# A change to a kernel

A Trainium2 kernel in raw Bass. Each change is traced through the code before it is run; then its result is given, and at the end why.

## The inputs

From the reference program:

~~~python
D_MODEL = 1024
BATCH = 1
SEQ = 512
DEPTH = 1
DEC_BATCH = 8
DEC_SEQ = 1
PAST_LEN = 4096
PAGE_SIZE = 128
CHUNK = 128
A_HEADS = 8
A_HEAD_DIM = D_MODEL // A_HEADS
A_WIDTH = A_HEADS * A_HEAD_DIM
B_HEAD_DIM = 64
B_HEADS = D_MODEL // B_HEAD_DIM
B_WIDTH = B_HEADS * B_HEAD_DIM
W_LORA = 64
A_LORA = 64
G_LORA = 128
SHIFT_WIDTH = 3 * B_WIDTH + W_LORA + A_LORA + G_LORA
OFF_U = 0
OFF_V = A_WIDTH
OFF_SHIFT = 2 * A_WIDTH
OFF_GATE_A = OFF_SHIFT + SHIFT_WIDTH
OFF_GATE_B = OFF_GATE_A + D_MODEL
IN_COLS = OFF_GATE_B + D_MODEL
N_GROUPS = 4
EXPERTS_PER_GROUP = 8
N_EXPERTS = N_GROUPS * EXPERTS_PER_GROUP
TOP_K = 2
D_EXPERT = 256
RMS_EPS = 1e-6
LN_EPS = 1e-5
GN_EPS = 64e-5
kernel_name = 'hybrid_sgu_rwkv7_hmoe_step'
~~~

The reference program's inputs, by name, type and shape:

~~~text
x_prompt: float32 [1, 512, 1024]
x_sample: float32 [8, 1, 1024]
state_wkv: float32 [1, 8, 16, 64, 64]
state_shift: float32 [1, 8, 3328]
norm_mix_w: float32 [1, 1024]
w_in: float32 [1, 1024, 7424]
sgu_ln_w: float32 [1, 8, 128]
sgu_ln_b: float32 [1, 8, 128]
sgu_w_s: float32 [1, 8, 128, 128]
sgu_b: float32 [1, 8, 128]
rwkv_mu: float32 [1, 3328]
w_lora_up: float32 [1, 64, 1024]
w_bias: float32 [1, 1024]
a_lora_up: float32 [1, 64, 1024]
a_bias: float32 [1, 1024]
g_lora_up: float32 [1, 128, 1024]
k_k: float32 [1, 1024]
k_a: float32 [1, 1024]
r_k: float32 [1, 16, 64]
lnx_w: float32 [1, 16, 64]
lnx_b: float32 [1, 16, 64]
proj_a: float32 [1, 1024, 1024]
proj_b: float32 [1, 1024, 1024]
w_out: float32 [1, 1024, 1024]
norm_ffn_w: float32 [1, 1024]
router_group: float32 [1, 1024, 4]
router_group_bias: float32 [1, 4]
router_expert: float32 [1, 1024, 32]
router_expert_bias: float32 [1, 32]
moe_w_gate: float32 [1, 32, 1024, 256]
moe_w_up: float32 [1, 32, 1024, 256]
moe_w_down: float32 [1, 32, 256, 1024]
norm_final_w: float32 [1024]
~~~

## The kernel

This version passes the check below. Parts that the changes do not touch are left out, as marked.

~~~python
import math
from collections import namedtuple
from contextlib import ExitStack
import concourse.bass as bass
from concourse import mybir
F32 = mybir.dt.float32
I32 = mybir.dt.int32
ALU = mybir.AluOpType
ACT = mybir.ActivationFunctionType
AX = mybir.AxisListType
P = 128
D = 1024
NK = D // P
TP = 512
TS = 8
T = TP + TS
TH = T // 2
NT = TP // P
# ... lines 19 to 31 left out
NE = 32
# ... lines 33 to 36 left out
SLOTS = 7
SPARE = 26 % SLOTS
DOWNS = 8
SPARE_D = NE % DOWNS
EXTRA = 2 * T // CAP
DECAY = -math.exp(-0.5)
RMS_EPS, LN_EPS, GN_EPS = 1e-6, 1e-5, 64e-5
# ... lines 44 to 51 left out
GATES_AHEAD = [("gate", 0), ("gate", 1)] + [(kind, n + 2 * (kind == "gate")) for n in range(NP - 2) for kind in ("branch", "gate")] \
    + [("branch", NP - 2), ("branch", NP - 1)]
class Steps:
    def __init__(self, eng, sem, base=0):
        self.eng, self.sem, self.n, self.base = eng, sem, 0, base
    def did(self, ins):
        ins.then_inc(self.sem, 1)
        self.n += 1
# ... lines 60 to 63 left out
def rsqrt(eng, step, y, x, t):
    bits = y.bitcast(I32)
    step.did(eng.tensor_scalar(bits, x.bitcast(I32), -0.5, float(0x5f3759df), ALU.mult, ALU.add))
    step.wait()
    for _ in range(3):
        step.did(eng.tensor_tensor(t, y, y, ALU.mult))
        step.wait()
        step.did(eng.scalar_tensor_tensor(out=t, in0=t, scalar=-0.5, in1=x, op0=ALU.mult, op1=ALU.mult))
        step.wait()
        step.did(eng.scalar_tensor_tensor(out=y, in0=t, scalar=1.5, in1=y, op0=ALU.add, op1=ALU.mult))
        step.wait()
# ... lines 75 to 79 left out
    start, rows = VEC[name]
# ... lines 81 to 83 left out
    def sem(name):
        sems.append(nc.alloc_semaphore(name))
        return sems[-1]
# ... lines 87 to 95 left out
        step.did(eng.affine_select(out=view, in_=view, compare_op=op, fill=fill, base=base,
                                   pattern=pattern, channel_multiplier=cm))
# ... lines 98 to 110 left out
    for half in range(2):
        rows = m.causal[HD * half:HD * (half + 1), :]
# ... lines 113 to 123 left out
    for half in range(2):
# ... lines 125 to 132 left out
    step.did(eng.scalar_tensor_tensor(out=out, in0=diff[:, :], scalar=mu, in1=cols[:, 1:T + 1],
                                      op0=ALU.mult, op1=ALU.add))
# ... lines 135 to 138 left out
    first = m.cum[own, pair, 0:CH]
# ... lines 140 to 175 left out
    def do(ins):
        step.did(ins)
        step.wait()
# ... lines 179 to 187 left out
def product(eng, bank, w, x, first=True, last=True):
# ... lines 189 to 194 left out
def rkv_blocks(m, w, s):
    low, high = w[:, s % SETS, 0:NK // 2, :], w[:, s % SETS, NK // 2:NK, :]
    half = NK // 2 * P
# ... lines 198 to 208 left out
def phase_inputs(nc, m, a):
    ctx, sb, ps, sem = open_phase(nc)
    with ctx:
        w = sb("rk_w", [P, SETS, NK, 2 * P])
        lw = m.sv[:, :, :].rearrange("p n c -> p (n c)")[:, 0:2 * P].rearrange("p (e c) -> p e c", e=2)
        cols = [[sb(f"rk_cols{n}{e}", [P, T + 1]) for e in range(2)] for n in range(2)]
        before = [sb(f"rk_before{e}", [P, T]) for e in range(2)]
# ... lines 216 to 223 left out
        rstd = sb("x_rstd", [P, NT + 1])
        half = sb("x_half", [P, NT + 1])
        x_tile = [m.wide[1][0:P, j * D:(j + 1) * D] for j in range(NT)] + [m.wide[2][0:TS, 0:D]]
        sq = m.wide[2][:, D:2 * D]
        rows = m.k_flat[:, 0:P]
# ... lines 229 to 256 left out
        s_pi, s_ex, s_norm_used, s_first = (sem("f_" + n) for n in ("pi", "ex", "norm_used", "first"))
# ... lines 258 to 340 left out
        def _(eng):
            def turn_x(at, j):
# ... lines 343 to 347 left out
                for h in range(2):
                    if at >= 2:
                        eng.wait_ge(s_xe, 2 * (at - 2) + h + 1)
                    for k in range(4):
                        kk = 4 * h + k
# ... lines 353 to 447 left out
        def _(eng):
# ... lines 449 to 495 left out
            def decays(p):
                eng.wait_ge(s_tw, p + 1)
                out = at_pair(m.cum, p).rearrange("p (c t) -> p c t", t=CH + 1)[:, :, 1:CH + 1]
                eng.activation(out, tw[:, 0:TP].rearrange("p (c t) -> p c t", t=CH), ACT.Identity, scale=DECAY / 2,
                               bias=decay[:, 0:1]).then_inc(s_decay, 1)
                eng.activation(m.lw_sample[:, p, :], tw[:, TP:T], ACT.Identity, scale=DECAY / 2, bias=decay[:, 0:1])\
                   .then_inc(s_decay, 1)
            def rate(p):
                eng.wait_ge(s_za_read, p + 1)
                eng.activation(at_pair(m.k, p), ta[p % 2][:, :], ACT.Identity, scale=m.half_bias[:, 2, p:p + 1],
                               bias=key[:, 2, p:p + 1]).then_inc(s_rate, 1)
# ... lines 507 to 521 left out
            def shifted(s, e):
                c = at_row(s % 3, s // 3 * 2 + e)
                mu, src = vec(m, "rwkv_mu")[:, c:c + 1], cols[s % 2][e]
# ... lines 525 to 571 left out
        def _(eng):
            def root(first, last):
                at = slice(first, last)
                eng.wait_ge(s_sq, last)
                eng.tensor_scalar(ms[:, at], ms[:, at], 1.0 / D, RMS_EPS, ALU.mult, ALU.add).then_inc(s_ms, 1)
                eng.wait_ge(s_ms, 2 if first else 1)
                rsqrt(eng, Steps(eng, s_rstd, RSQRT_STEPS if first else 0), rstd[:, at], ms[:, at], half[:, at])
            def columns(at, j):
                n = P if j < NT else TS
                for h in range(2):
                    eng.wait_ge(s_xt, 2 * at + h + 1)
                    w = vec(m, "norm_mix_w")[:, 4 * h:4 * h + 4].unsqueeze(2).to_broadcast([P, 4, n])
                    src = psx[2 * (at % 2) + h][:, 0:4 * n].rearrange("p (k t) -> p k t", t=n)
# ... lines 585 to 696 left out
            def scaled(p):
                eng.wait_ge(s_rn, p + 1)
                eng.scalar_tensor_tensor(out=at_pair(m.kk, p), in0=at_pair(m.kk, p), scalar=key[:, 0, p:p + 1],
                                         in1=at_pair(m.bonus, p), op0=ALU.mult, op1=ALU.mult)
                eng.scalar_tensor_tensor(out=at_pair(m.br, p), in0=at_pair(m.br, p), scalar=key[:, 1, p:p + 1],
                                         in1=at_pair(m.bonus, p), op0=ALU.mult, op1=ALU.mult).then_inc(s_norm_used, 1)
# ... lines 703 to 767 left out
def phase_chunks(nc, m, a):
    ctx, sb, ps, sem = open_phase(nc)
    with ctx:
# ... lines 771 to 782 left out
        bank = [[m.psv[:, 0], m.psv[:, 1], ps("ck_b02", [P, 512]), ps("ck_b03", [P, 512])],
                [ps(f"ck_b1{n}", [P, 512]) for n in range(4)]]
        s_step, s_zero, s_px, s_pi, s_ar, s_bk, s_fin, s_sto, s_out = \
# ... lines 786 to 801 left out
        def b64(ap, at=0):
# ... lines 803 to 972 left out
        def _(eng):
# ... lines 974 to 990 left out
            for c in range(NC):
# ... lines 992 to 994 left out
                for g in range(G):
                    if c:
                        eng.wait_ge(s_st[g], c)
                        eng.wait_ge(s_y[g], c)
                        eng.activation(wv[lo, grp(g), 0, :], st[lo, grp(g), :], ACT.Copy).then_inc(s_s0[g], 1)
                for g in range(G):
                    eng.wait_ge(s_tk[g], c + 1)
                    eng.activation(bkt[:, grp(g), :], b4(bank[g][2]), ACT.Copy).then_inc(s_bkt[g], 1)
                eng.wait_ge(s_tb[1], c + 1)
                eng.activation(wv[hi, grp(1), 0, :], b64(bank[1][3])[hi], ACT.Copy).then_inc(s_v_e[1], 1)
                eng.activation(wv[lo, grp(1), 1, :], b64(bank[1][3])[lo], ACT.Copy).then_inc(s_v_e[1], 1)
                for lv in range(NL):
                    if lv < NL - 1:
                        for g in range(G):
                            eng.wait_ge(s_z[g], c * (NL - 1) + lv + 1)
                            eng.activation(Z[:, grp(g), :], b64(bank[g][2]), ACT.Copy).then_inc(s_z_e[g], 1)
                    if lv == 2:
                        for g in range(G):
                            eng.wait_ge(s_rhs[g], c + 1)
                            eng.activation(rh[:, grp(g), :], b64(bank[g][0]), ACT.Copy).then_inc(s_rh_e[g], 1)
                    for g in range(G):
                        eng.wait_ge(s_x[g], c * NL + lv + 1)
                        eng.activation(X[:, grp(g), :], b64(bank[g][3]), ACT.Copy).then_inc(s_x_e[g], 1)
                    if lv == 0 and c + 1 < NC:
                        exponentials(c + 1)
                    if lv == 3:
                        for g in range(G):
                            eng.wait_ge(s_ry[g], c + 1)
                            eng.activation(m.r[:, grp(g), tokens(c)], b64(bank[g][0], GP * HD), ACT.Copy).then_inc(s_rh_e[g], 1)
                for g in range(G):
                    eng.wait_ge(s_u[g], c + 1)
                    eng.activation(wv[lo, grp(g), 0, :], b64(bank[g][2])[lo], ACT.Copy).then_inc(s_u_e[g], 1)
            for g in range(G):
                eng.wait_ge(s_fin, g + 1)
                eng.activation(sto[:, grp(g), :], b4(bank[g][2])[0:HD], ACT.Copy).then_inc(s_sto, 1)
# ... lines 1030 to 1142 left out
        def _(eng):
# ... lines 1144 to 1146 left out
            eng.dma_start(a["new_shift_prompt"][0, 0].rearrange("(c p) -> c p", p=P), sh[0:NSH, 0, :]).then_inc(s_out, 16)
            eng.dma_start(a["new_shift_sample"][0, 0:2].rearrange("t (c p) -> (t c) p", p=P), sh[NSH:3 * NSH, 0, :]).then_inc(s_out, 16)
            for n in range(1, 3):
                eng.dma_start(a["new_shift_sample"][0, 3 * n - 1:3 * n + 2].rearrange("t (c p) -> (t c) p", p=P), sh[:, n, :])\
                   .then_inc(s_out, 16)
# ... lines 1152 to 1154 left out
            eng.wait_ge(s_out, 64)
def phase_gating(nc, m, a):
    ctx, sb, ps, sem = open_phase(nc)
    with ctx:
# ... lines 1159 to 1168 left out
        rstd = sb("uv_rstd", [P, NT + 1])
# ... lines 1170 to 1180 left out
        kept = ps("uv_kept", [P, 512])
        (s_row, s_bias, s_xf, s_gv, s_gu, s_t, s_t1, s_sum, s_mv, s_ln, s_rs, s_vn, s_sp, s_ya, s_step, s_zero, s_eps, s_cv,
         s_ws, s_piece, s_pool) = \
            (sem("u_" + n) for n in ("row", "bias", "xf", "gv", "gu", "t", "t1", "sum", "mv", "ln", "rs", "vn", "sp", "ya", "step",
# ... lines 1185 to 1197 left out
        def _(eng):
            for t, src in ((lnw, a["sgu_ln_w"]), (lnb, a["sgu_ln_b"])):
                eng.dma_start(t[:, :], row(src)).then_inc(s_row, 16)
# ... lines 1201 to 1290 left out
        def _(eng):
            def root(h):
                eng.wait_ge(s_eps, 1)
                eng.wait_ge(s_mv, h + 1)
                eng.activation(lnv[:, :], mv[:, :, 1], ACT.Ln, bias=eps[:, 0:1]).then_inc(s_ln, 1)
                eng.wait_ge(s_ln, h + 1)
                eng.activation(rstd[:, :], lnv[:, :], ACT.Exp, scale=-0.5).then_inc(s_rs, 1)
            for h in range(NP + 1):
# ... lines 1299 to 1302 left out
                eng.activation(tile_a(h)[:, late], bank_x[:, 0:TH], ACT.Copy).then_inc(s_t1, 1)
# ... lines 1304 to 1314 left out
            def do(ins):
                step.did(ins)
                step.wait()
# ... lines 1318 to 1427 left out
def load_set(eng, m, a, i):
    kind, pair = GATES_AHEAD[i]
    stage_b, proj = pair >= NP // 2, kind == "branch"
    src = (a["proj_b"] if stage_b else a["proj_a"]) if proj else a["w_in"]
    first = (0 if proj else OFF_GB if stage_b else OFF_GA) + pair % (NP // 2) * 2 * P
    eng.dma_start(m.w_set[:, i % SETS], w_cols(src, slice(first, first + 2 * P))).then_inc(m.s_set[i % SETS], 16)
def phase_merge(nc, m, a):
    ctx, sb, ps, sem = open_phase(nc)
    with ctx:
        og = sb("mg_og", [P, 3, T])
        ogs = sb("mg_ogs", [P, NP, TS])
        sq = sb("mg_sq", [P, TP])
# ... lines 1440 to 1451 left out
        (s_t1, s_sum, s_xg, s_xp, s_g, s_mul, s_mg, s_ws, s_m, s_yc, s_sq, s_v, s_var, s_l, s_og, s_ogs, s_ln, s_rs,
         s_yb, s_step, s_rows) = \
            (sem("m_" + n) for n in ("t1", "sum", "xg", "xp", "g", "mul", "mg", "ws", "m", "yc", "sq", "v", "var", "l",
# ... lines 1455 to 1457 left out
        y_sample = m.r[:, :, TP:T]
# ... lines 1459 to 1479 left out
        def _(eng):
            eng.dma_start(m.gf[:, :], a["norm_ffn_w"].partition_broadcast(P).rearrange("p l d -> p (l d)")).then_inc(m.s_rt, 16)
            for name, cols in (("group", slice(0, NG)), ("expert", slice(NG, NG + NE))):
                eng.dma_start(m.rt[:, :, cols], a["router_" + name][0].rearrange("(k p) c -> p k c", p=P)).then_inc(m.s_rt, 16)
# ... lines 1484 to 1501 left out
        def _(eng):
# ... lines 1503 to 1515 left out
            def variance(p):
# ... lines 1517 to 1519 left out
                eng.matmul(psn[1][:, :], m.headones[:, :], sq[:, :], start=True, stop=True).then_inc(s_v, 1)
# ... lines 1521 to 1524 left out
            def sample_mean():
                eng.wait_ge(s_ysr, 1)
                eng.matmul(by_pair(means), m.headones[:, :], y_sample, start=True, stop=True).then_inc(s_ms, 1)
# ... lines 1528 to 1531 left out
            for i in range(1, n_sets):
# ... lines 1533 to 1536 left out
                if i > 1:
# ... lines 1538 to 1545 left out
                    if i == 2:
                        eng.wait_ge(s_rows, 2)
                    if i == NP + 2:
                        eng.wait_ge(s_rows, 6)
# ... lines 1550 to 1559 left out
                if i == 2:
                    eng.wait_ge(s_rows, 3)
                if i == NP + 2:
                    eng.wait_ge(s_rows, 7)
# ... lines 1564 to 1576 left out
                if i == 2:
                    eng.wait_ge(s_rows, 4)
                if i == NP + 2:
                    eng.wait_ge(s_rows, 8)
# ... lines 1581 to 1589 left out
        def _(eng):
            def inverse_root(p):
# ... lines 1592 to 1597 left out
                eng.activation(var[:, p % 2, :], var[:, p % 2, :], ACT.Exp, scale=-0.5).then_inc(s_rs, 1)
                if p == 2:
                    eng.wait_ge(s_lns, 1)
                    eng.activation(vars_[:, :, :], vars_[:, :, :], ACT.Exp, scale=-0.5).then_inc(s_rss, 1)
            for i in range(1, n_sets):
# ... lines 1603 to 1610 left out
                eng.activation(dst[:, 0, late], bank_x[:, 0:TH], ACT.Copy).then_inc(s_t1, 1)
                if p < NP:
# ... lines 1613 to 1615 left out
                    eng.activation(sq[:, :], m.r[:, p, 0:TP], ACT.Square).then_inc(s_sq, 1)
                if 1 <= p < NP:
                    inverse_root(p - 1)
                if p < NP:
# ... lines 1620 to 1622 left out
                    eng.activation(split(og[:, p % 3, :]), halves(psl), ACT.Copy).then_inc(s_og, 1)
                    eng.wait_ge(s_og, p + 1)
                    eng.activation(ogs[:, p, :], og[:, p % 3, TP:T], ACT.Copy).then_inc(s_ogs, 1)
                if p == NP - 1:
                    inverse_root(p)
                if p == 1:
                    eng.wait_ge(s_ycs, 1)
                    eng.activation(sqs[:, :, :], y_sample, ACT.Square).then_inc(s_sqs, 1)
                if kind == "gate":
                    eng.wait_ge(m.s_prod, 7 * i - 4)
                    eng.activation(dst[:, 0, early], bank_x[:, 0:TH], ACT.Sigmoid).then_inc(s_xg, 1)
                    eng.wait_ge(s_sum, 5 * i - 1)
                    eng.activation(dst[:, 0, late], dst[:, 0, late], ACT.Sigmoid).then_inc(s_g, 1)
                    eng.wait_ge(s_sum, 5 * i)
                    eng.activation(dst[:, 1, :], dst[:, 1, :], ACT.Sigmoid).then_inc(s_g, 1)
        @block.vector
        def _(eng):
            step = Steps(eng, s_step)
            def do(ins):
                step.did(ins)
                step.wait()
# ... lines 1644 to 1653 left out
            def scaled(p):
                y = m.r[:, p, 0:TP]
                eng.wait_ge(s_rs, p + 1)
                step.did(eng.scalar_tensor_tensor(out=y, in0=y, scalar=math.sqrt(HD), in1=var[:, p % 2, :],
                                                  op0=ALU.mult, op1=ALU.mult))
# ... lines 1659 to 1692 left out
            def first_sum(x):
                eng.tensor_tensor(x.s1, x.a21, x.a22, ALU.add).then_inc(s_rows, 1)
            def second_sum(x, done):
                eng.wait_ge(s_rows, done + 1)
                eng.tensor_tensor(x.s2, x.s1, x.a11, ALU.subtract).then_inc(s_rows, 1)
            def third_sum(x, done):
                eng.wait_ge(s_rows, done + 2)
                eng.tensor_tensor(x.s3, x.a11, x.a21, ALU.subtract).then_inc(s_rows, 1)
            def fourth_sum(x, done):
                eng.wait_ge(s_rows, done + 2)
                eng.tensor_tensor(x.s4, x.a12, x.s2, ALU.subtract).then_inc(s_rows, 1)
            def u2(i):
                dst = tiles_of(i)
                eng.wait_ge(s_t1, i)
                eng.wait_ge(m.s_prod, 7 * i - 5)
                eng.tensor_tensor(dst[:, 1, early], bank_y[:, 0:TH], dst[:, 0, late], ALU.add).then_inc(s_sum, 1)
            def u3(i):
                dst = tiles_of(i)
                eng.wait_ge(m.s_prod, 7 * i - 3)
                eng.tensor_tensor(dst[:, 1, late], bank_y[:, 0:TH], dst[:, 0, late], ALU.add).then_inc(s_sum, 1)
            def c22(i):
                dst = tiles_of(i)
                eng.wait_ge(m.s_prod, 7 * i - 2)
                eng.wait_ge(s_sum, 5 * i - 3)
                eng.tensor_tensor(dst[:, 1, late], bank_w[:, 0:TH], dst[:, 1, late], ALU.add).then_inc(s_sum, 1)
            def c21(i):
                dst = tiles_of(i)
                eng.wait_ge(m.s_prod, 7 * i - 1)
                eng.tensor_tensor(dst[:, 0, late], bank_y[:, 0:TH], dst[:, 0, late], ALU.add).then_inc(s_sum, 1)
            def c12(i):
                dst = tiles_of(i)
                eng.wait_ge(m.s_prod, 7 * i)
                eng.wait_ge(s_sum, 5 * i - 4)
                eng.tensor_tensor(dst[:, 1, early], bank_w[:, 0:TH], dst[:, 1, early], ALU.add).then_inc(s_sum, 1)
            def c11(i):
                q, dst = GATES_AHEAD[i][1], tiles_of(i)
# ... lines 1729 to 1731 left out
                eng.tensor_tensor(dst[:, 0, early], bank_x[:, 0:TH], g[:, q % 3, 0, early], ALU.mult).then_inc(s_xp, 1)
            def weighted(i):
                q, dst = GATES_AHEAD[i][1], tiles_of(i)
# ... lines 1735 to 1738 left out
                eng.tensor_tensor(dst[:, 1, :], dst[:, 1, :], g[:, q % 3, 1, :], ALU.mult).then_inc(s_mul, 1)
            def merged(i):
                q, dst = GATES_AHEAD[i][1], tiles_of(i)
                if q >= NP // 2:
# ... lines 1743 to 1746 left out
                    eng.tensor_tensor(m.mg[:, at:at + 2, :], dst[:, :, :], m.mg[:, at:at + 2, :], ALU.add).then_inc(s_mg, 1)
            for i in range(1, n_sets):
# ... lines 1749 to 1779 left out
                if 1 <= p < NP:
                    scaled(p - 1)
# ... lines 1782 to 1806 left out
        def _(eng):
            state_update(eng, m, Steps(eng, s_state), NP - 1)
            for i in range(2, n_sets):
                eng.wait_ge(m.s_set[i % SETS], 16 * (i // SETS) + 16)
# ... lines 1811 to 1819 stand in the diff
def load_down(eng, m, a, x, expert):
    eng.dma_start(m.wd[x][:, :, :], a["moe_w_down"][0, bass.ds(expert, 1)].rearrange("a (k p) c -> p (a k) c", p=P))\
       .then_inc(m.s_down[x], 16)
# ... lines 1823 to 1826 left out
def phase_tail(nc, m, a):
    ctx, sb, ps, sem = open_phase(nc)
    NTT = NT + 1
    NL = NG + NE
    with ctx:
        w_hi = m.w_hi
# ... lines 1833 to 1838 left out
        rstd = sb("tl_rstd", [P, NTT])
        half = sb("tl_half", [P, NTT])
# ... lines 1841 to 1844 left out
        nth = sb("ro_nth", [P, EXTRA])
# ... lines 1846 to 1871 left out
        lists_in = sb("ro_lists_in", [P, 4 * NTT * NE])
        picked = sb("ro_picked", [P, 2, P])
# ... lines 1874 to 1879 stand in the diff
        psC = ps("tl_psC", [P, 2, 512])
        psr, psl = psC[:, 0, :], psC[:, 1, :]
        pso = (psA, psB)
        psg = (psA[:, 0, :], psA[:, 1, :])
        psd = (psB[:, 0, :], psB[:, 1, :])
# ... lines 1885 to 1891 left out
        w_parts = (m.w_out_lo, w_hi[:, :].rearrange("p (k c) -> p k c", c=D))
# ... lines 1893 to 1907 left out
        as_slot = lambda flat: flat.rearrange("p (n k f) -> p n k f", n=2, f=DE)
        m.wgu += [as_slot(m.w_lo[:, :]), as_slot(m.mg_flat[:, 0:2 * NK * DE]), as_slot(w_hi[:, :])]
        m.wd += [x2w[:, 0:2, :], x2w[:, 2:4, :], xnT_all[:, :].rearrange("p (k c) -> p k c", c=D), m.wd_last]
# ... lines 1911 to 1919 stand in the diff
        s_keep = [sem(f"o_keep{j}") for j in range(NTT)]
        (s_w, s_o, s_os, s_lo, s_x2, s_sq, s_ms, s_xn, s_t1, s_t2, s_ts, s_te, s_te2, s_tes, s_r, s_lg, s_rts, s_zero,
         s_step) = (sem("o_" + n) for n in ("w", "o", "os", "lo", "x2", "sq", "ms", "xn", "t1", "t2", "ts", "te", "te2",
# ... lines 1923 to 1927 left out
        s_y = [sem(f"e_y{n}") for n in range(2)]
        (s_list, s_list_x, s_t, s_xgT, s_gu, s_sg, s_h, s_ht, s_hte, s_down, s_yo, s_now, s_gate, s_gu_free, s_d_free) = \
# ... lines 1930 to 1944 stand in the diff
        def passes(eng):
            eng.wait_ge(s_passes, 1)
            return eng.value_load(m.passes[0:1, 0:1], min_val=1, max_val=EXTRA)
        @code.sync
        def _(eng):
# ... lines 1950 to 1952 left out
            for x in range(4):
                load_gate_up(eng, m, a, x, x)
# ... lines 1955 to 1962 left out
            load_gate_up(eng, m, a, 4, 4)
            eng.wait_ge(s_o, NT)
            load_gate_up(eng, m, a, 5, 5)
            load_gate_up(eng, m, a, 6, 6)
# ... lines 1967 to 1970 left out
                eng.wait_ge(s_keep[j], 16)
            eng.wait_ge(s_xn, NTT)
# ... lines 1973 to 1979 stand in the diff
            n = passes(eng)
# ... lines 1981 to 1987 stand in the diff
            eng.wait_ge(s_down, 30)
# ... lines 1989 to 1995 stand in the diff
            eng.dma_start(fys[0:TS, :, :], rows[TP:T]).then_inc(s_fy[NT], 16)
            for j in range(NT):
                eng.dma_start(fy[j // 2][:, j % 2, :, :], rows[j * P:(j + 1) * P]).then_inc(s_fy[j], 16)
# ... lines 1999 to 2007 stand in the diff
            eng.iota(pr[:, :], [[-1, NE]], base=NE, channel_multiplier=0, allow_small_or_imprecise_dtypes=True).then_inc(s_io, 1)
            eng.iota(nth[:, :], [[1, EXTRA]], base=0, channel_multiplier=0, allow_small_or_imprecise_dtypes=True).then_inc(s_io, 1)
# ... lines 2010 to 2014 left out
            for t in (oh, rk, top, logits, member, pg):
                eng.memset(t[tuple([slice(None)] * len(t.shape))], 0.0).then_inc(s_io, 1)
# ... lines 2017 to 2024 left out
            def scatter_block(k):
                eng.wait_ge(s_yo, k + 1)
# ... lines 2027 to 2047 left out
            with eng.Fori(0, n) as q:
# ... lines 2049 to 2054 left out
                eng.wait_ge(s_yo, q + (NE + 1))
# ... lines 2056 to 2059 left out
        def _(eng):
# ... lines 2061 to 2178 left out
            count_tile(3).then_inc(s_tot, 1)
            def turn(at):
                for kk in range(NK):
# ... lines 2182 to 2192 stand in the diff
                last.then_inc(s_gu, 1)
            def turn_h(out):
                eng.transpose(psh[:, 0:P], sg[:, out, :], m.ident[:, :]).then_inc(s_ht, 1)
            def down(x, out):
                for kk in range(DE // P):
                    for h, rows in enumerate(halves_of):
                        last = eng.matmul(psd[out][rows, :], hT[:, out, kk, :], m.wd[x][:, kk, h * 512:(h + 1) * 512],
                                          start=(kk == 0), stop=(kk == DE // P - 1))
# ... lines 2201 to 2206 left out
            def down_block(k):
                eng.wait_ge(s_hte, k + 1)
                eng.wait_ge(m.s_down[k % DOWNS], 16 * (k // DOWNS + 1))
                if k >= 2:
                    eng.wait_ge(s_yo, k - 1)
                down(k % DOWNS, k % 2)
            eng.wait_ge(s_te, NT)
            eng.wait_ge(s_te2, NT)
            for k in range(NE):
# ... lines 2216 to 2222 stand in the diff
                    down_block(k - 1)
                eng.wait_ge(s_h, k + 1)
                if k:
# ... lines 2226 to 2229 left out
                if k == 4:
                    eng.wait_ge(s_over, 1)
                    for j in range(NTT):
                        for c in range(2):
                            for rows in halves_of:
                                last = eng.matmul(psl[rows, 320:320 + 2 * EXTRA], at_slot_x[0:size[j], c, at[j], :],
                                                  at_list_x[0:size[j], c, at[j], :],
                                                  start=False, stop=False, skip_group_check=True)
                    last.then_inc(s_listed_x, 1)
            down_block(NE - 1)
# ... lines 2240 to 2246 stand in the diff
                eng.wait_ge(s_hte, q + (NE + 1))
                eng.wait_ge(m.s_down[SPARE_D], q * 16 + (NE // DOWNS + 1) * 16)
                eng.wait_ge(s_yo, q + NE)
# ... lines 2250 to 2252 left out
            def kept(ps2, j):
                for h in range(2):
                    eng.matmul(ps2[:, h, :], m.ident[:, :], fx[:, j, h * 512:(h + 1) * 512], start=True, stop=False,
                               skip_group_check=True)
            def combined(ps2, j):
# ... lines 2258 to 2272 stand in the diff
            def square(j):
                n, i = size[j], nth_of[j]
                eng.wait_ge(s_x2, i)
                if i > 1:
                    eng.wait_ge(s_sq, i - 1)
                eng.activation(square_out[j][0:n, :], x2(j), ACT.Square, accum_out=ms[0:n, i - 1:i]).then_inc(s_sq, 1)
            def store(j):
                n, i = size[j], nth_of[j]
# ... lines 2281 to 2283 left out
            def evacuate(j, half, s_from, s_to):
                eng.wait_ge(s_from, j + 1)
                if j >= 2:
                    eng.wait_ge(s_r, j - 1)
                eng.activation(xnT[:, j % 2, 4 * half:4 * half + 4, :], psT[:, half, :].rearrange("p (k t) -> p k t", t=P),
                               ACT.Copy).then_inc(s_to, 1)
# ... lines 2290 to 2308 left out
            def rows(at, src=psT):
                eng.activation(xgT[:, at, 0:4, :], src[:, 0, :].rearrange("p (k s) -> p k s", s=P), ACT.Copy).then_inc(s_xgT, 1)
            eng.wait_ge(s_t, 1)
            eng.wait_ge(s_tok[0], 16)
            rows(0, psA)
# ... lines 2314 to 2317 left out
            eng.activation(warm[:, :], ms[:, 0:1], ACT.Silu)
            def silu(out, scale):
                eng.activation(sg[:, out, :], psg[out][:, 0:P], ACT.Silu, scale=scale).then_inc(s_sg, 1)
            def hidden(out):
                eng.activation(hT[:, out, :, :], psh[:, 0:P].rearrange("p (k s) -> p k s", s=CAP), ACT.Copy).then_inc(s_hte, 1)
# ... lines 2323 to 2335 left out
            with eng.Fori(0, n) as q:
                eng.wait_ge(s_now, q * 2 + 1)
                eng.wait_ge(s_gu, q + (NE + 1))
                silu(0, rs_now[:, 0:1])
                eng.sem_inc(s_gu_free, 1)
                eng.wait_ge(s_ht, q + (NE + 1))
# ... lines 2342 to 2364 stand in the diff
            def do(ins):
# ... lines 2366 to 2371 stand in the diff
                if j < NT:
                    eng.wait_ge(s_o, j + 1)
                    row = x2w[:, j, :].rearrange("p (h c) -> p h c", h=2)
# ... lines 2375 to 2384 left out
            def stats(first, last):
                cols = slice(first, last)
                eng.wait_ge(s_sq, last)
                do(eng.tensor_scalar(ms[:, cols], ms[:, cols], 1.0 / D, RMS_EPS, ALU.mult, ALU.add))
                rsqrt(eng, step, rstd[:, cols], ms[:, cols], half[:, cols])
            def weighted(j):
                n = size[j]
                eng.wait_ge(s_x2, nth_of[j])
                eng.tensor_tensor(xn[0:n, j, :].rearrange("s (k p) -> s p k", p=P), x2(j).rearrange("s (p k) -> s p k", k=NK),
                                  gf[0:n, :].rearrange("s (p k) -> s p k", k=NK), ALU.mult).then_inc(s_xn, 1)
            def choose(group):
                first, count = at[group[0]], len(group)
                here = slice(first, first + count)
                lg = logits[:, here, :]
                for j in group:
                    n = size[j]
                    eng.scalar_tensor_tensor(out=logits[0:n, at[j], :], in0=psr[0:n, j * NL:(j + 1) * NL],
                                             scalar=rstd[0:n, at[j]:at[j] + 1], in1=m.rb[0:n, :], op0=ALU.mult, op1=ALU.add)\
                       .then_inc(s_lg, 1)
                step.wait()
                eng.wait_ge(s_lg, first + count)
                w32, b4, b32, most = trial[:, 0:count, :], q4[:, 0:count, :], marks[:, 0:count, :], mx[:, 0:count]
# ... lines 2407 to 2433 left out
            def place(first, last):
                count = last - first
# ... lines 2436 to 2448 left out
            def pick(first, last):
# ... lines 2450 to 2452 left out
                for i in range(first, last, 2):
                    count = min(2, last - i)
# ... lines 2455 to 2459 left out
            def turned(at, src=psT):
                eng.tensor_copy(xgT[:, at, 4:8, :], src[:, 1, :].rearrange("p (k s) -> p k s", s=P)).then_inc(s_xgT, 1)
# ... lines 2462 to 2514 left out
            def product(out, scale):
                eng.scalar_tensor_tensor(out=sg[:, out, :], in0=psg[out][:, P:2 * P], scalar=scale, in1=sg[:, out, :],
                                         op0=ALU.mult, op1=ALU.mult).then_inc(s_h, 1)
            def result(out):
                eng.tensor_copy(yo[:, out, :], psd[out]).then_inc(s_yo, 1)
# ... lines 2520 to 2545 left out
            def overflow_lists():
# ... lines 2547 to 2558 left out
                do(eng.tensor_tensor(flags, nth[:, :].unsqueeze(1).unsqueeze(1).to_broadcast(lists16),
                                     lates[:, :, :].unsqueeze(3).to_broadcast(lists16), ALU.is_equal))
                do(eng.tensor_tensor(at_list_x[:, :, :, 0:EXTRA], flags, val[:, :, :].unsqueeze(3).to_broadcast(lists16), ALU.mult))
                for c in range(2):
                    do(eng.tensor_tensor(flags[:, c], flags[:, c], rstd[:, :].unsqueeze(2).to_broadcast([P, NTT, EXTRA]), ALU.mult))
# ... lines 2564 to 2567 left out
            def extra_indices():
# ... lines 2569 to 2571 left out
                for h, rows in enumerate(halves_of):
                    step.did(eng.tensor_scalar(sidx[rows, NE:NE + EXTRA], lists_x[rows, :], 2.0, float(2 * EMPTY + h),
                                               ALU.mult, ALU.add))
                step.wait()
                do(eng.tensor_scalar(xidx[:, 0:EXTRA], xidx[:, 0:EXTRA], -1 - PITCH, None, ALU.bitwise_and))
# ... lines 2577 to 2583 stand in the diff
                eng.sem_inc(s_diag, 1)
            weights()
            for k in range(NE):
# ... lines 2587 to 2617 left out
            def sum_up(j):
                n = size[j]
                dst = fx[:, j, :] if j < NT else fxs
                eng.wait_ge(s_fy[j], 16)
                for c in range(2):
                    y = fy[j // 2][:, j % 2, c, :] if j < NT else fys[0:TS, c, :]
                    last = eng.scalar_tensor_tensor(out=dst, in0=y, scalar=m.weight[0:n, c, at[j]:at[j] + 1], in1=dst,
                                                    op0=ALU.mult, op1=ALU.add)
# ... lines 2626 to 2653 stand in the diff
          'router_expert_bias', 'moe_w_gate', 'moe_w_up', 'moe_w_down', 'norm_final_w')
OUTPUTS = (("y_prompt", (1, TP, D)), ("y_sample", (TS, 1, D)), ("new_wkv_prompt", (1, 1, 2 * NP, HD, HD)),
           ("new_shift_prompt", (1, 1, SHIFT)), ("new_wkv_sample", (1, TS, 2 * NP, HD, HD)),
# ... lines 2657 to 2659 left out
def build(nc, a):
    m = Memory()
    m.flat = {name: a[name].rearrange("l h d -> (l h d)" if name in ("r_k", "lnx_w", "lnx_b") else "l d -> (l d)")
# ... lines 2663 to 2669 left out
    whole, sb = scope()
    with whole:
# ... lines 2672 to 2682 left out
        m.s_gate_up = [[whole.enter_context(nc.semaphore(f"s_gate_up{x}{half}")) for half in range(2)] for x in range(SLOTS)]
# ... lines 2684 to 2693 left out
        m.w_hi = spare[:, 0:NK // 2 * D]
        mixer, sb = scope()
        with mixer:
# ... lines 2697 to 2744 left out
            m.psA = across.enter_context(nc.psum_tensor("tl_psA", [P, 2, 512], F32))
            phase_merge(nc, m, a)
        late, sb = scope()
# ... lines 2748 to 2770 left out
~~~

## The check

Each version is built for the chip and then run in the instruction-level simulator with its race detector on. The run must end, and the outputs must be finite and agree with the reference within bounds. A version can fail by a data race, a semaphore race, a deadlock, NaN or inf, wrong values, a read of memory that it has not written, or a refusal by the build. The simulator fills memory that was never written with NaN and refuses most reads of bytes that still belong to an earlier tile. The race detector takes semaphore waits and drains, with what follows from them, as order. Queue order serves between TensorE's matmuls and transposes, except in the row-tile case below; on another engine it does not order a compute instruction's write after an earlier compute instruction's read, whatever the distance. It also counts as data races, when nothing orders them, two engines on one PSUM bank and 32-partition quadrant, reads included; two matmuls from different row tiles of one tiling mode into one bank and quadrant; and two Pool instructions in which different Q7 cores both read or both write the same 16 partitions, the cores being counted from each operand's start partition. A wait on an engine's compute instruction covers its earlier compute instructions. Most reads of SBUF or PSUM bytes last written under another tensor's name are refused, padding included.

## Change 1, to the kernel above

~~~diff
--- before.py
+++ after.py
@@ -1811,9 +1811,10 @@
                 if i > 2:
                     eng.wait_ge(m.s_prod, 7 * (i - 2))
                 weight_sums(eng, set_blocks(m, i), s_ws, 4 * (i - 2))
-def load_gate_up(eng, m, a, x, expert):
-    for half, sem in enumerate(m.s_gate_up[x]):
-        rows = slice(half * NK // 2, (half + 1) * NK // 2)
+HALVED = NE - 3
+def load_gate_up(eng, m, a, x, expert, halved=False):
+    for half, sem in enumerate(m.s_gate_up[x][:1 + halved]):
+        rows = slice(half * NK // 2, (half + 1) * NK // 2) if halved else slice(0, NK)
         for n, src in enumerate((a["moe_w_gate"], a["moe_w_up"])):
             eng.dma_start(m.wgu[x][:, n, rows, :],
                           src[0, bass.ds(expert, 1)].rearrange("a (p k) f -> p (a k) f", p=P)[:, rows, :]).then_inc(sem, 16)
@@ -1874,6 +1875,8 @@
         want = sb("ro_want", [P, NTT, 2])
         warm = sb("ex_warm", [P, 1])
         fms = sb("fi_ms", [P, NTT])
+        deviation = sb("fi_deviation", [P, NTT])
+        f_eps = sb("fi_eps", [P, 1])
         psA = m.psA
         psB = m.psv
         psT = ps("tl_psT", [P, 2, 512])
@@ -1911,9 +1914,10 @@
         fx = m.w_lo[:, :].rearrange("p (j d) -> p j d", d=D)
         fy = [t[:, 0:4 * D].rearrange("p (j c d) -> p j c d", j=2, c=2) for t in m.wide[0:2]]
         fys, fxs = m.wd[0], m.wd[1][0:TS, 0, :]
-        diag = w_hi[:, 0:4 * P].rearrange("p (j c s) -> p j c s", j=2, c=2)
+        diag = w_hi[:, 0:6 * P].rearrange("p (j c s) -> p j c s", j=3, c=2)
         junk = w_hi[:, D:3 * D].rearrange("p (n d) -> p n d", d=D)
         gf = m.gf
+        gained = {NT: fys[0:TS, 0, :], 0: fx[:, 0, :], 1: fx[:, 1, :], 2: fx[:, 2, :], 3: fy[1][:, 1, 0, :]}
         square_out = {0: xn[:, 1, :], NT: xn[:, 1, :], 1: xn[:, 2, :], 2: xn[:, 3, :], 3: xnT_all[:, 0:D]}
         s_x = [sem(f"o_in{j}") for j in range(NTT)]
         s_tok = [sem(f"o_tok{j}") for j in range(NTT)]
@@ -1930,15 +1934,15 @@
             (sem("e_" + n) for n in ("list", "list_x", "t", "xgT", "gu", "sg", "h", "ht", "hte", "d", "yo", "now", "gate",
                                      "gu_free", "d_free"))
         s_fy = [sem(f"f_y{j}") for j in range(NTT)]
-        s_fx, s_diag, s_fp, s_fs, s_fsq, s_fo, s_out = \
-            (sem("f_" + n) for n in ("x", "diag", "p", "s", "sq", "o", "out"))
+        s_fx, s_gf, s_diag, s_fp, s_fs, s_fsq, s_dev, s_gain, s_root, s_fo, s_out = \
+            (sem("f_" + n) for n in ("x", "gf", "diag", "p", "s", "sq", "dev", "gain", "root", "o", "out"))
         size = [P] * NT + [TS]
         order = (0, NT, 1, 2, 3)
         at = {j: i for i, j in enumerate(order)}
         nth_of = {j: i + 1 for i, j in enumerate(order)}
         groups = ((0, NT), (1, 2), (3,))
         halves_of = (slice(0, CAP), slice(CAP, P))
-        final = (NT, 0, 1, 2, 3)
+        final = (NT, 0, 1, 3, 2)
         code = ctx.enter_context(nc.Block())
         def x2(j):
             return x2w[:, j, :] if j < NT else x2s[0:TS, :]
@@ -1973,7 +1977,7 @@
             load_down(eng, m, a, 5, 5)
             for k in range(SLOTS, NE):
                 eng.wait_ge(s_gu, k - SLOTS + 1)
-                load_gate_up(eng, m, a, k % SLOTS, k)
+                load_gate_up(eng, m, a, k % SLOTS, k, k >= HALVED)
                 if k >= DOWNS:
                     eng.wait_ge(s_down, k - DOWNS + 1)
                     load_down(eng, m, a, k % DOWNS, k)
@@ -1981,7 +1985,7 @@
             with eng.Fori(0, n) as q:
                 e = eng.value_load(m.block_expert[0:1, bass.ds(q, 1)], min_val=0, max_val=NE - 1)
                 eng.wait_ge(s_gu_free, q + 1)
-                load_gate_up(eng, m, a, SPARE, e)
+                load_gate_up(eng, m, a, SPARE, e, True)
                 eng.wait_ge(s_d_free, q + 1)
                 load_down(eng, m, a, SPARE_D, e)
             eng.wait_ge(s_gu, 26)
@@ -1989,7 +1993,7 @@
             for j in range(NT):
                 eng.dma_start(fx[:, j, :], m.d_x2[j * P:(j + 1) * P, :]).then_inc(s_fx, 16)
             eng.dma_start(fxs, m.d_x2[TP:T, :]).then_inc(s_fx, 16)
-            eng.dma_start(gf[:, :], a["norm_final_w"].partition_broadcast(P)).then_inc(s_fx, 16)
+            eng.dma_start(gf[:, :], a["norm_final_w"].partition_broadcast(P)).then_inc(s_gf, 16)
             eng.wait_ge(s_y[0], n * 16 + NE // 2 * 16)
             eng.wait_ge(s_y[1], NE // 2 * 16)
             rows = m.d_y2.rearrange("(c t h) d -> t c (h d)", c=2, h=2)
@@ -1999,9 +2003,9 @@
             for i, j in enumerate(final):
                 eng.wait_ge(s_fo, i + 1)
                 if j < NT:
-                    eng.dma_start(a["y_prompt"][0, j * P:(j + 1) * P, :], fx[:, j, :]).then_inc(s_out, 16)
+                    eng.dma_start(a["y_prompt"][0, j * P:(j + 1) * P, :], gained[j]).then_inc(s_out, 16)
                 else:
-                    eng.dma_start(a["y_sample"][:, 0, :], fxs).then_inc(s_out, 16)
+                    eng.dma_start(a["y_sample"][:, 0, :], gained[j]).then_inc(s_out, 16)
             eng.wait_ge(s_out, 16 * NTT)
         @code.gpsimd
         def _(eng):
@@ -2182,11 +2186,13 @@
                     last = eng.transpose(psT[:, kk // 4, (kk % 4) * P:(kk % 4 + 1) * P], xg[:, at, kk * P:(kk + 1) * P],
                                          m.ident[:, :])
                 last.then_inc(s_t, 1)
-            def gate_up(x, at, slots_of, out, loaded):
+            def gate_up(x, at, slots_of, out, loaded, second_half):
                 w = m.wgu[x].rearrange("p n k (h f) -> p k n h f", h=2)
                 for kk in range(NK):
-                    if kk % 4 == 0:
-                        eng.wait_ge(m.s_gate_up[x][kk // 4], loaded)
+                    if kk == 0:
+                        eng.wait_ge(m.s_gate_up[x][0], loaded)
+                    if kk == NK // 2 and second_half is not None:
+                        eng.wait_ge(m.s_gate_up[x][1], second_half)
                     for h, rows in enumerate(halves_of):
                         last = eng.matmul(psg[out][rows, 0:DE].rearrange("s (n f) -> s n f", n=2),
                                           xgT[:, at, kk, slots_of], w[:, kk, :, h, :], start=(kk == 0), stop=(kk == NK - 1))
@@ -2216,7 +2222,7 @@
                 eng.wait_ge(s_xgT, 2 * (k // 2) + 2)
                 if k >= 2:
                     eng.wait_ge(s_h, k - 1)
-                gate_up(k % SLOTS, k // 2 % 2, halves_of[k % 2], k % 2, 32 * (k // SLOTS + 1))
+                gate_up(k % SLOTS, k // 2 % 2, halves_of[k % 2], k % 2, 32 * (k // SLOTS + 1), 32 if k >= HALVED else None)
                 if turned_at(k):
                     turn_pair(turned_at(k))
                 if k:
@@ -2240,7 +2246,7 @@
             with eng.Fori(0, n) as q:
                 eng.wait_ge(s_xgT, q * 2 + (NE + 2))
                 eng.wait_ge(s_h, q + NE)
-                gate_up(SPARE, 0, halves_of[0], 0, q * 32 + 160)
+                gate_up(SPARE, 0, halves_of[0], 0, q * 32 + 160, q * 32 + 32)
                 eng.wait_ge(s_h, q + (NE + 1))
                 eng.wait_ge(s_hte, q + NE)
                 turn_h(0)
@@ -2258,15 +2264,19 @@
                 eng.wait_ge(s_fy[j], 16)
                 for c in range(2):
                     for h in range(2):
-                        last = eng.matmul(ps2[:, h, :], diag[:, j // 2, c, :], fy[j // 2][:, j % 2, c, h * 512:(h + 1) * 512],
+                        last = eng.matmul(ps2[:, h, :], diag[:, j, c, :], fy[j // 2][:, j % 2, c, h * 512:(h + 1) * 512],
                                           start=False, stop=(c == 1), skip_group_check=True)
                 last.then_inc(s_fp, 1)
-            eng.wait_ge(s_fx, 16 * (NT + 2))
+            eng.wait_ge(s_fx, 16 * (NT + 1))
             eng.wait_ge(s_diag, 1)
+            eng.wait_ge(s_h, n + NE)
             kept(psA, 0)
+            eng.wait_ge(s_yo, n + NE)
+            kept(psB, 1)
             eng.wait_ge(s_xgT, n * 2 + (NE + 2))
             kept(psT, 2)
             combined(psA, 0)
+            combined(psB, 1)
             combined(psT, 2)
         @code.scalar
         def _(eng):
@@ -2342,23 +2352,37 @@
                 hidden(0)
                 eng.wait_ge(s_t, q + (NE // 2 + 2))
                 rows(0)
-            def square_final(i, src, r):
-                eng.activation(junk[0:r, i % 2, :], src, ACT.Square, accum_out=fms[0:r, i:i + 1]).then_inc(s_fsq, 1)
             flat = lambda ps2: ps2.rearrange("p h c -> p (h c)")
+            summed = {NT: fxs, 0: flat(psA[:, :, :]), 1: flat(psB[:, :, :]), 2: flat(psT[:, :, :]), 3: fx[:, 3, :]}
+            def square_final(i):
+                j = final[i]
+                r = size[j]
+                if i:
+                    eng.wait_ge(s_fsq, i)
+                if j in (0, 1, 2):
+                    eng.wait_ge(s_fp, j + 1)
+                else:
+                    eng.wait_ge(s_fs, 1 if j == NT else 2)
+                eng.activation(junk[0:r, i % 2, :], summed[j], ACT.Square, accum_out=fms[0:r, i:i + 1]).then_inc(s_fsq, 1)
+                eng.wait_ge(s_fsq, i + 1)
+                eng.activation(deviation[:, i:i + 1], fms[:, i:i + 1], ACT.Sqrt, bias=f_eps[:, 0:1], scale=1.0 / D).then_inc(s_dev, 1)
+            def scale_final(i):
+                r = size[final[i]]
+                eng.wait_ge(s_gain, i + 1)
+                eng.wait_ge(s_root, i + 1)
+                eng.activation(gained[final[i]], gained[final[i]], ACT.Copy, scale=rstd[0:r, i:i + 1]).then_inc(s_fo, 1)
+            eng.activation(warm[:, :], f_eps[:, 0:1], ACT.Sqrt)
             eng.wait_ge(s_gu, NE)
-            eng.wait_ge(s_fs, 1)
-            square_final(0, fxs, TS)
-            eng.wait_ge(s_fp, 1)
-            square_final(1, flat(psA[:, :, :]), P)
-            eng.wait_ge(s_fs, 2)
-            eng.wait_ge(s_fsq, 1)
-            square_final(2, fx[:, 1, :], P)
-            eng.wait_ge(s_fp, 2)
-            eng.wait_ge(s_fsq, 2)
-            square_final(3, flat(psT[:, :, :]), P)
-            eng.wait_ge(s_fs, 3)
-            eng.wait_ge(s_fsq, 3)
-            square_final(4, fx[:, 3, :], P)
+            square_final(0)
+            scale_final(0)
+            square_final(1)
+            scale_final(1)
+            square_final(2)
+            scale_final(2)
+            square_final(3)
+            square_final(4)
+            scale_final(3)
+            scale_final(4)
         @code.vector
         def _(eng):
             step = Steps(eng, s_step)
@@ -2366,6 +2390,7 @@
                 step.did(ins)
                 step.wait()
             eng.memset(fms[:, :], 1.0)
+            eng.memset(f_eps[:, :], RMS_EPS)
             eng.memset(ms[:, :], 1.0).then_inc(s_zero, 1)
             def add(j):
                 eng.wait_ge(s_x[j], 16)
@@ -2577,7 +2602,7 @@
                 eng.tensor_copy(gidx[:, NE // 2:NE // 2 + 1], xidx[:, 0:1]).then_inc(s_list_x, 1)
             def diagonals():
                 eng.wait_ge(s_gu, NE - 4)
-                for d, j in enumerate((0, 2)):
+                for d, j in enumerate((0, 1, 2)):
                     for c in range(2):
                         step.did(eng.tensor_scalar(diag[:, d, c, :], m.ident[:, :], m.weight[:, c, at[j]:at[j] + 1], None, ALU.mult))
                 step.wait()
@@ -2626,28 +2651,38 @@
                     if c == 0:
                         do(last)
                 last.then_inc(s_fs, 1)
-            def scaled(i, src, dst, gain):
-                n = size[final[i]]
-                eng.scalar_tensor_tensor(out=dst, in0=src, scalar=rstd[0:n, i:i + 1], in1=gain, op0=ALU.mult, op1=ALU.mult)\
-                   .then_inc(s_fo, 1)
             by_half = lambda ap: ap.rearrange("p (h c) -> p h c", h=2)
-            eng.wait_ge(s_fx, 16 * (NT + 2))
-            def root(first, last):
-                cols = slice(first, last)
-                eng.wait_ge(s_fsq, last)
-                do(eng.tensor_scalar(fms[:, cols], fms[:, cols], 1.0 / D, RMS_EPS, ALU.mult, ALU.add))
-                rsqrt(eng, step, rstd[:, cols], fms[:, cols], half[:, cols])
+            def gain(i):
+                j = final[i]
+                if j in (0, 1, 2):
+                    eng.wait_ge(s_fp, j + 1)
+                    last = eng.tensor_tensor(by_half(gained[j]), (psA, psB, psT)[j][:, :, :], by_half(gf[:, :]), ALU.mult)
+                else:
+                    eng.wait_ge(s_fs, 1 if j == NT else 2)
+                    last = eng.tensor_tensor(gained[j], fxs if j == NT else fx[:, j, :], gf[0:size[j], :], ALU.mult)
+                last.then_inc(s_gain, 1)
+            def root(i):
+                y, x, t = rstd[:, i:i + 1], fms[:, i:i + 1], half[:, i:i + 1]
+                eng.wait_ge(s_dev, i + 1)
+                step.did(eng.tensor_scalar(x, x, 1.0 / D, RMS_EPS, ALU.mult, ALU.add))
+                do(eng.reciprocal(y, deviation[:, i:i + 1]))
+                do(eng.tensor_tensor(t, y, y, ALU.mult))
+                do(eng.scalar_tensor_tensor(out=t, in0=t, scalar=-0.5, in1=x, op0=ALU.mult, op1=ALU.mult))
+                eng.scalar_tensor_tensor(out=y, in0=t, scalar=1.5, in1=y, op0=ALU.add, op1=ALU.mult).then_inc(s_root, 1)
+            eng.wait_ge(s_fx, 16 * (NT + 1))
             sum_up(NT)
-            root(0, 1)
-            sum_up(1)
-            scaled(0, fxs, fxs, gf[0:TS, :])
-            root(1, 3)
+            eng.wait_ge(s_gf, 16)
+            gain(0)
+            root(0)
+            gain(1)
+            root(1)
+            gain(2)
             sum_up(3)
-            scaled(1, psA[:, :, :], by_half(fx[:, 0, :]), by_half(gf[:, :]))
-            scaled(2, fx[:, 1, :], fx[:, 1, :], gf[:, :])
-            root(3, 5)
-            scaled(3, psT[:, :, :], by_half(fx[:, 2, :]), by_half(gf[:, :]))
-            scaled(4, fx[:, 3, :], fx[:, 3, :], gf[:, :])
+            root(2)
+            gain(3)
+            root(3)
+            gain(4)
+            root(4)
 INPUTS = ('x_prompt', 'x_sample', 'state_wkv', 'state_shift', 'norm_mix_w', 'w_in', 'sgu_ln_w', 'sgu_ln_b', 'sgu_w_s',
           'sgu_b', 'rwkv_mu', 'w_lora_up', 'w_bias', 'a_lora_up', 'a_bias', 'g_lora_up', 'k_k', 'k_a', 'r_k', 'lnx_w',
           'lnx_b', 'proj_a', 'proj_b', 'w_out', 'norm_ffn_w', 'router_group', 'router_group_bias', 'router_expert',
~~~

### Trace

1. The diff, hunk by hunk.
- `load_gate_up`: with `halved=False`, only `s_gate_up[x][0]` is used and all NK=8 rows are loaded. With True, two halves and two semaphores. `HALVED = 29`.
- New SBUF tiles `deviation` [P,5] and `f_eps` [P,1].
- `diag` grows to `w_hi[:, 0:6*P]`. New `gained` map of output buffers.
- New semaphores `s_gf`, `s_dev`, `s_gain`, `s_root`. `final` becomes (NT,0,1,3,2).
- Sync: loads for k>=29 and for the extras are halved, `gf` counts on `s_gf`, and stores read `gained[j]`.
- PE: `gate_up` gains `second_half`. Token tile 1 now goes through `psB`, with waits on `s_h` and `s_yo`.
- Scalar: `square_final` and `scale_final`, with Sqrt into `deviation`.
- Vector: `f_eps` memset, three diagonals, `gain` and `root` in place of `scaled` and the old root.

2. Do the gate/up counts agree? A full load is two DMAs of 16, so 32 on semaphore 0. Slot 0 holds k=0,7,14,21,28, and k=28 waits 32*5=160 after five loads. k=29 is slot 1, its fifth load: semaphore 0 reaches 160, and semaphore 1 reaches 32 for the first time. k=30 and 31 (slots 2, 3) match. SPARE=5 holds 5,12,19,26, giving 128. Extra q then waits 160+32q on semaphore 0 and 32q+32 on semaphore 1, which agrees at q=0 and at q=15 (640 and 512). Each reload follows `s_gu` or `s_gu_free`, so no two loads of a slot mix. Closed.

3. Does the larger `diag` overwrite live weights? `w_hi` is slot 6, last used by k=27. `diagonals` waits `s_gu >= NE - 4` = 28, which is that product. Columns 0:768 stay below `junk`, which starts at 1024. PE reads `diag[:, j, c, :]` for j=0,1,2 after `s_diag`. Closed.

4. Are the new constants written first? `f_eps` is memset on vector ahead of the `ms` memset that increments `s_zero`. Scalar later waits `s_x2`, a later vector instruction, in `square`, so the memset is covered before the Sqrt warm-up. `fms` is set to 1.0 in full, so rows 8..127 of column 0 are defined for the Sqrt. `deviation` is written over all partitions before the reciprocal, under `s_dev`. Closed.

5. PE reuse of banks. `psA` holds `psg`; `eng.wait_ge(s_h, n + NE)` follows every product that reads it. `psB` holds `psd`; `eng.wait_ge(s_yo, n + NE)` follows every `result`, one per expert plus n extras. `psT` waits `n*2+(NE+2)`, being 32 pair copies, 2 for the first extra and 2 per pass. `s_fx` collects 4+1 DMAs = 80 = 16*(NT+1). `s_fp` becomes 1, 2, 3 for tiles 0, 1, 2. Closed.

6. Destinations of `gain`. Tile NT writes `fys` row block 0 after `s_fs >= 1`, past the last read in `sum_up(NT)`. Tile 3 writes `fy[1][:,1,0,:]` after `s_fs >= 2`; PE reads only `fy[1][:,0]` for tile 2. Tiles 0, 1, 2 write `fx[:, j, :]`, which PE read in `kept`, after `s_fp >= j + 1`, which covers it. Stores follow `s_fo`, in the order of `final`. Closed.

7. Is there a cycle between scalar and vector? Vector: sum_up(NT), gain 0, root 0 (needs dev 1), gain 1, root 1 (dev 2), gain 2, sum_up(3), root 2 (dev 3), gain 3, root 3 (dev 4), gain 4, root 4 (dev 5). Scalar: square 0, scale 0 (root 1), square 1, scale 1 (root 2), square 2, scale 2 (root 3), square 3 (`s_fs` 2), square 4 (`s_fp` 3), scale 3, scale 4. Each wait names an event already ahead in this interleaving. No deadlock.

8. Do scalar and vector meet on a PSUM bank? `summed` gives scalar `flat(psA)` for j=0, and `square_final(1)` reads it after
`eng.wait_ge(s_fsq, i)` (1) and `eng.wait_ge(s_fp, j + 1)` (1).
Vector's `gain(1)` has `eng.wait_ge(s_fp, j + 1)` (1) and then reads `(psA, psB, psT)[j][:, :, :]`, both banks, all quadrants.
Could an earlier wait put one after the other? Before `gain(1)`, vector last waited on scalar in `root(0)` for `s_dev >= 1`, which is the Sqrt of tile NT and precedes `square_final(1)`. Before `square_final(1)`, scalar last waited on vector in `scale_final(0)` for `s_gain >= 1` and `s_root >= 1`, which are gain 0 and root 0 and precede gain 1. So neither `gain(1)` nor `square_final(1)` waits for the other. The old code had `scaled(1, psA...)` after `root(1, 3)`, which waited `s_fsq` 3, past the square; that wait went with the removed block.

9. Is a pair of reads harmless? The Trainium skill's PSUM page says ScalarE and VectorE reading the same bank and quadrant raise `PSUM_COLLISION`, read against read included, and the check counts this as a data race. The pair is also close in time: after root 0, vector goes to gain 1 at once, while scalar does only the short scale 0 over 1024 columns and then the square. The vector read of 1024 fp32 from PSUM lasts about as long as that scale, so the reads can be adjacent or overlap. On order alone the pair is open on every schedule.

10. Remaining tiles. `gain(2)` and `square_final(2)` read `psB`. Gain 2 follows `s_dev >= 2` only, and square 2 follows `s_root >= 2` only, so this pair is open too. For `psT`, `gain(4)` follows `root(3)`, which waits `s_dev >= 4`, while `square_final(4)` comes after the fourth Sqrt and waits `s_fsq >= 4`, scalar's own square, and `s_fp >= 3`: also open. Tiles NT and 3 lie in SBUF, where these two reads, by scalar and vector, do no harm.

11. `root` internals: the write of `x` follows `s_dev`, so scalar has read `fms`. Each chained step has `do`, and the last `y` is covered by `s_root`. The scalar in-place scale by a [P,1] operand matches the engine's function. Space grows by a few bytes.

12. Weighing: counts, lifetimes and waits for the weight halves hold, and values would be right arithmetically. The fault is the unordered pair of reads of `psA` by scalar and vector, repeated on `psB` and `psT`. It is met first at tile 0 of the final norm, and no printed line orders it. The forecast is a data race by PSUM bank conflict.

Verdict before the run: it fails with a data race (chance of passing: 5 in 100).

### Result

The version failed with a data race.

~~~text
PsumBankConflict: PSUM bank conflict (core 0): Activation READ(tl_psA) and the earlier DVE READ(tl_psA) both use PSUM bank 2, partitions 0-31, and nothing orders them: the earlier instruction is DVE instruction #1168 and engine Activation is only synchronized with DVE instructions through #1167.
Prior Instruction I-12521 : DVE TensorTensor wait:S[f_p]>=1 out=[dt.float32@w_lo_set:[[4096, 128], [1, 1024]]] in=[dt.float32@tl_psA_set:[[1024, 128], [1, 1024]], dt.float32@gf_set:[[1024, 128], [1, 1024]]] op=AluOpType.mult  update:S[f_gain]++1
Current Instruction I-11875 : ACT Activation wait:S[f_p]>=1 out=[dt.float32@spare_set+2048:[[4160, 128], [1, 1024]], dt.float32@fi_ms_set+1:[[5, 128], [1, 1]]] in=[dt.float32@tl_psA_set:[[1024, 128], [1, 1024]], 0, 1, 0] func=ActivationFunctionType.Square  update:S[f_sq]++1
~~~

## Trying a fix

Steps 8 and 10 found this: the message's bank 2 of `tl_psA` is read by `gain(1)` (DVE #1168) and `square_final(1)`, Activation being synchronized only through #1167. `gain` must wait for its tile's square on `s_fsq`; one line covers all three PSUM tiles.

~~~diff
--- before.py
+++ after.py
@@ -2657,4 +2657,5 @@
                 if j in (0, 1, 2):
                     eng.wait_ge(s_fp, j + 1)
+                    eng.wait_ge(s_fsq, i + 1)
                     last = eng.tensor_tensor(by_half(gained[j]), (psA, psB, psT)[j][:, :, :], by_half(gf[:, :]), ALU.mult)
                 else:
~~~

`gain(1)`, `gain(2)` and `gain(4)` wait for `s_fsq` 2, 3 and 5, the completed squares of the same banks. Those squares need at most `s_gain` 3 and `s_root` 3, from earlier vector code, so no cycle forms. Each later increment of `s_fsq` is ordered after the counted ones by `square_final`. No space or count changes. The remaining risk is a later fault in the new final norm that the stop at tile 0 hid. Chance of passing: 88 in 100.

The patched version passed the check.

The pass confirms that `s_fsq` 2, 3 and 5 order the PSUM reads of `gain` after the squares without deadlock; it says nothing of a chip, where the patched version was not run. This cures the fault. It gives up the freedom of `gain` to read a bank before its square. "`gain` must wait" is too strong: `square_final` waiting for `s_gain` `i + 1` would order each pair too. The printed code shows no other place to mend.

## Why change 1 failed

The deciding rule is in the check's terms and in the Trainium skill's PSUM page: ScalarE and VectorE may not use one bank and quadrant at once, reads against reads included. Before the change, `scaled(1, psA...)` followed `root(1, 3)` with its `s_fsq` 3, and `scaled(3, psT...)` followed `root(3, 5)`. On a chip, overlapping reads raise `PSUM_COLLISION` and mostly return wrong data, by that page.

The trace in hindsight. Step 8 decided it, naming the `psA` pair and the last wait on each side. The message confirms the pair and scalar's side; vector's side rests on the printed code. Step 9 gave the rule.

Step 11 is false in "Each chained step has `do`": the first `tensor_scalar` uses `step.did`, and its wait comes in the `do` of the reciprocal that follows. Nothing changes.

Step 10's pairs on `psB` and `psT` are unordered by the printed waits, but the failing run stopped at the first pair. The patched version orders both through `s_fsq` 3 and 5, so no run showed them as failures.

The pass supports steps 2 and 3 on the halved weight loads and the larger `diag`, which the patched version keeps, though no run tested either alone. It fits step 7 too, whose order of events holds with the three added waits. Step 4 leaned on left-out lines for the vector increment of `s_x2`.

To carry over. When a PSUM read by VectorE is split off and moved ahead of a wait that ScalarE's read of the same bank and quadrant used to satisfy, check that some chain of waits still orders the two reads, in either direction, since two reads that overlap there collide too.
